# A change to a kernel

A Trainium2 kernel in raw Bass. Each change is traced through the code before it is run; then its result is given, and at the end why.

## The inputs

From the reference program:

~~~python
D_MODEL = 1024
BATCH = 1
SEQ = 512
DEPTH = 1
DEC_BATCH = 8
DEC_SEQ = 4
PAST_LEN = 2048
PAGE_SIZE = 128
HEAD_DIM = 64
D_ATT = D_MODEL
N_ATT_HEADS = D_ATT // HEAD_DIM
D_SSM = D_MODEL
N_SSM_HEADS = D_SSM // HEAD_DIM
N_SSM_GROUPS = 2
D_STATE = 128
CONV_WIDTH = 4
CONV_DIM = D_SSM + 2 * N_SSM_GROUPS * D_STATE
SSD_CHUNK = 128
D_MIX = D_ATT + D_SSM
DILATED_CONFIGS = ((128, 1), (512, 4), (2048, 16))
MAX_WINDOW = 2048
ATT_BLOCK = 128
PEER_HEADS = 8
PEER_NKEYS = 128
PEER_EXPERTS = PEER_NKEYS * PEER_NKEYS
PEER_TOPK = 16
PEER_DKEY = 256
PEER_BLOCK = 128
LN_EPS = 1e-5
RMS_EPS = 1e-5
ALPHA = (2 * DEPTH) ** 0.25
BETA = (8 * DEPTH) ** -0.25
Q_OFF = 0
K_OFF = D_ATT
V_OFF = 2 * D_ATT
Z_OFF = 3 * D_ATT
XBC_OFF = Z_OFF + D_SSM
DT_OFF = XBC_OFF + CONV_DIM
N_IN = DT_OFF + N_SSM_HEADS
kernel_name = 'hybrid_ssd_dilated_peer_step'
~~~

The reference program's inputs, by name, type and shape:

~~~text
x_prompt: float32 [1, 512, 1024]
x_sample: float32 [8, 4, 1024]
cache_k: float32 [1, 8, 2048, 16, 64]
cache_v: float32 [1, 8, 2048, 16, 64]
state_conv: float32 [1, 8, 3, 1536]
state_ssm: float32 [1, 8, 16, 64, 128]
w_in: float32 [1, 1024, 5648]
conv_w: float32 [1, 1536, 4]
conv_b: float32 [1, 1536]
dt_bias: float32 [1, 16]
a_log: float32 [1, 16]
d_skip: float32 [1, 16]
ssm_norm_g: float32 [1, 1024]
w_out: float32 [1, 2048, 1024]
ln1_g: float32 [1, 1024]
ln1_b: float32 [1, 1024]
peer_wq: float32 [1, 1024, 2048]
peer_keys: float32 [1, 2, 128, 128]
peer_u: float32 [1, 16384, 1024]
peer_v: float32 [1, 16384, 1024]
ln2_g: float32 [1, 1024]
ln2_b: float32 [1, 1024]
~~~

## The kernel

This version passes the check below. Parts that the changes do not touch are left out, as marked.

~~~python
import math
from contextlib import ExitStack
import numpy as np
import concourse.bass as bass
from concourse import mybir
F32 = mybir.dt.float32
U32 = mybir.dt.uint32
F32R = mybir.dt.float32r
I32 = mybir.dt.int32
ALU = mybir.AluOpType
ACT = mybir.ActivationFunctionType
AX = mybir.AxisListType
P = 128
D = 1024
DC = D // P
SEQ, NB, NT = 512, 8, 4
NS = NB * NT
TOK = SEQ + NS
HALF = TOK // 2
QT = SEQ // P
TILES = QT + 1
H, E = 16, 64
GR, N = 2, 128
CW = 4
XF = 12
# ... lines 26 to 28 left out
KOLD = 96
KEYS = 512 + KOLD * NT
KB = KEYS // P
KALL = KEYS + NT
# ... lines 33 to 39 left out
def rows(i):
    return P if i < QT else NS
# ... lines 42 to 50 left out
def sample_positions():
    old = (np.arange(KOLD)[:, None] * 16 + np.arange(NT)[None, :]).ravel()
# ... lines 53 to 60 left out
    same = (l // NT == i // NT) & (l < NS) & (i < NS)
# ... lines 62 to 82 left out
CONST_W = CONST_TABLE.shape[1]
class Steps:
    def __init__(self, sem):
        self.sem, self.base, self.n = sem, 0, 0
# ... lines 87 to 90 left out
    def wait(self, eng):
        eng.wait_ge(self.sem, self.base + self.n)
    def enter(self, i, per):
        self.outer, self.per = self.base + self.n, per
        self.base, self.n = self.outer + i * per, 0
    def leave(self, count):
        assert self.n == self.per, (self.n, self.per)
        self.base, self.n = self.outer + count * self.per, 0
def layer(nc, t):
    ctx = ExitStack()
    with ctx:
        def sem(name):
            return ctx.enter_context(nc.semaphore(name))
        KW = 256
        overlays = []
        def overlay(at, *dims, kind=F32):
            n = len(overlays)
            with nc.sbuf_tensor(f"under{n}", [P, int(at * KW)], F32):
                with nc.sbuf_tensor(f"overlay{n}", [P, int(np.prod(dims))], kind) as tensor:
                    overlays.append((tensor, dims))
            return shaped(tensor[:, :], dims)
        with nc.sbuf_tensor("arena", [P, 206 * KW], F32) as arena:
# ... lines 113 to 119 left out
        def cut(at, *dims):
            n = int(np.prod(dims))
            assert at * KW + n <= 206 * KW, (at, dims)
            return shaped(arena[:, int(at * KW):int(at * KW) + n], dims)
        def product(pe, out, lhs, rhs, start, stop):
            pe.matmul(out, lhs[0], rhs[0], start=start, stop=False)
            pe.matmul(out, lhs[0], rhs[1], start=False, stop=False)
            return pe.matmul(out, lhs[1], rhs[0], start=False, stop=stop)
        consts = cut(0, CONST_W)
        def const(name):
            at, w = CONST_AT[name]
            return consts[:, at:at + w]
        ident, ones = const("ident"), const("ones")
        small = lambda at, *dims: cut(6.25 + at / KW, *dims)
        qk = cut(10, 16, TOK)
# ... lines 135 to 156 stand in the diff
        dt, dA = small(108, TILES, H), small(188, TILES, H)
        tmpa, tmpb = small(268, TILES, H), small(348, TILES, H)
        nmax, den, rden = small(428, 4), small(432, 4), small(436, 4)
        negA = small(440, H)
        eacs, wend, etot = small(456, H), small(472, H), small(488, H)
        wsum = small(504, H)
# ... lines 163 to 176 stand in the diff
        staged, bias_in = sem("staged"), [sem(f"bias_in{s}") for s in range(2)]
        scores_ready, max_ready = sem("scores_ready"), sem("max_ready")
        attT_ready, attT_kept = sem("attT_ready"), sem("attT_kept")
        stores = [0]
        def store(eng, dst, src):
            eng.dma_start(dst, src).then_inc(stored, 16)
            stores[0] += 16
        block = ctx.enter_context(nc.Block())
        copied = sem("copied")
        CHUNK = (WIN - NT) * D // 16
        PIECE = CHUNK // 16
        def copy_cache(sp, side, x):
            src, dst = (("cache_k", "o_ks"), ("cache_vall", "o_vsall"))[side]
            cutout = lambda ap, lo: ap.rearrange("b s d -> b (s d)")[:, bass.ds(x * CHUNK + lo, CHUNK)]\
# ... lines 191 to 273 stand in the diff
            dve.wait_ge(consts_in, 96)
            dve.wait_ge(zeroed, 2)
            for i in range(TILES):
                r = rows(i)
                step(dve.tensor_tensor(dt[0:r, i], bank[0:r, 6, i * H:(i + 1) * H], dtb[0:r], ALU.add))
            step.wait(dve)
            after["abs"] = step(dve.scalar_tensor_tensor(tmpa, dt, -1.0, dt, ALU.mult, ALU.max))
            dve.wait_ge(dt_made, 1)
            after["u"] = step(dve.tensor_scalar(tmpb, tmpa, 1.0, None, ALU.add))
            step.wait(dve)
            after["ratio"] = step(dve.tensor_scalar(ratio, tmpb, 1.0, 1e-30, ALU.subtract, ALU.max))
            step.wait(dve)
            step(dve.reciprocal(ratio_r, ratio))
            step.wait(dve)
            step(dve.tensor_tensor(tmpa, tmpa, ratio_r, ALU.mult))
            step.wait(dve)
            dve.wait_ge(dt_made, 3)
            step(dve.tensor_tensor(tmpb, tmpb, tmpa, ALU.mult))
            step.wait(dve)
            step(dve.scalar_tensor_tensor(dt, dt, 0.0, tmpb, ALU.max, ALU.add))
            step.wait(dve)
            after["dA"] = step(dve.scalar_tensor_tensor(
                dA, dt, -1.0, negA.unsqueeze(1).to_broadcast([P, TILES, H]), ALU.mult, ALU.mult))
        def act_dt(act):
            act.wait_ge(dve_chain.sem, after["abs"])
            act.activation(tmpa, tmpa, ACT.Exp, scale=-1.0).then_inc(dt_made, 1)
# ... lines 300 to 351 stand in the diff
        s_free, exp_done, turned, pt_kept, pv_done, att_kept = (
            sem(n) for n in ("s_free", "exp_done", "turned", "pt_kept", "pv_done", "att_kept"))
        def units(pp):
# ... lines 355 to 361 stand in the diff
                for s in range(2):
                    sp.wait_ge(s_free, k * 8 + (4 * s - 4 + 2))
                    sp.dma_start(bst[:, s], t["prompt_bias"][bass.ds(k * 2 + s, 1)].rearrange("h p n -> p (h n)"))\
# ... lines 365 to 375 stand in the diff
                for s in range(2):
                    pool.wait_ge(scores_ready, k * 16 + (8 * s - 8))
                    pair(k * 2 + s, s)
# ... lines 379 to 386 stand in the diff
                    pe.wait_ge(staged, pp * 4 + (2 * s + 2))
                pe.wait_ge(s_free, u + 1)
                k = (i + 1) * P
                pe.matmul(bank[:, n % 2, 0:k], qst[E * r:E * r + E, s, i * P:(i + 1) * P], kst[E * r:E * r + E, s, 0:k],
                          start=True, stop=True).then_inc(scores_ready, 1)
            def turn(n, s, r, i, u):
                pe.wait_ge(exp_done, u + 3)
                pe.wait_ge(pt_kept, u + 1)
                for kt in range(i + 1):
                    mm = pe.transpose(bank[:, 2 + n % 2, kt * P:(kt + 1) * P], pst[:, n % 2, kt * P:(kt + 1) * P], ident)
# ... lines 397 to 421 left out
        def dve_attend(dve):
            dve.sem_inc(s_free, 2)
            dve.sem_inc(att_kept, 2)
            def bias(n, s, r, i, u):
# ... lines 426 to 430 left out
                dve.scalar_tensor_tensor(sst[:, n % 2, 0:k], bank[:, n % 2, 0:k], E ** -0.5, bst[:, r, SEQ - k:SEQ],
                                         ALU.mult, ALU.add).then_inc(s_free, 1)
                dve.wait_ge(s_free, u + 3)
                dve.tensor_reduce(nmax[:, n % 4:n % 4 + 1], sst[:, n % 2, 0:k], AX.X, ALU.max, negate=True).then_inc(max_ready, 1)
            def norm(n, s, r, i, u):
                dve.wait_ge(exp_done, u + 3)
                dve_chain(dve.reciprocal(rden[:, n % 4:n % 4 + 1], den[:, n % 4:n % 4 + 1]))
                dve_chain.wait(dve)
                dve.wait_ge(pv_done, u + 3)
                dve.tensor_scalar(att[:, i, bass.ds(pp * (4 * E) + (2 * s + r) * E, E)], bank[:, 4 + n % 2, 0:E],
                                  rden[:, n % 4:n % 4 + 1], None, ALU.mult).then_inc(att_kept, 1)
# ... lines 442 to 450 left out
        def act_attend(act):
            act.sem_inc(exp_done, 2)
            act.sem_inc(pt_kept, 2)
# ... lines 454 to 459 left out
            def keep(n, s, r, i, u):
                act.wait_ge(turned, u + 3)
                act.wait_ge(pv_done, u + 1)
                k = (i + 1) * P
                act.copy(ptst[:, n % 2, 0:k], bank[:, 2 + n % 2, 0:k]).then_inc(pt_kept, 1)
            with act.Fori(0, H // 4) as pp:
                us = list(units(pp))
                for n in range(16 + 1):
                    if n < 16:
                        exp(*us[n])
                    if n >= 1:
                        keep(*us[n - 1])
            for n in range(2 * QT):
                i, c0 = n // 2, 4 * (n % 2)
                act.wait_ge(attT_ready, n + 1)
                act.copy(mixT[:, c0:c0 + 4, i * P:(i + 1) * P], bank[:, 6 + n % 2, :].rearrange("p (c n) -> p c n", c=4)).then_inc(attT_kept, 1)
# ... lines 476 to 478 left out
        d_biased, d_max, d_exp, d_scaled, d_turned, d_kept, d_pv, d_out = (
            sem(n) for n in ("d_biased", "d_max", "d_exp", "d_scaled", "d_turned", "d_kept", "d_pv", "d_out"))
# ... lines 481 to 496 stand in the diff
                    if not (first and c < 4):
                        sp.wait_ge(k_used, b0 * DC + (c - 2 + 2 * DC))
                    s = c // 2 % 2
                    sp.dma_start(kring[:, 2 * s:2 * s + 2, 0:KEYS], t["cache_kT"][bass.ds(b0, 1), c:c + 2].rearrange("b c p n -> p (b c) n"))\
# ... lines 501 to 503 left out
            sp.wait_ge(vs_stored, 16)
            for b in range(NB):
                store(sp, t["o_ks"][b, WIN - NT:], ksam[b * NT:(b + 1) * NT])
                store(sp, t["o_vsall"][b, WIN - NT:], vz[b * NT:(b + 1) * NT, QT, 0:D])
# ... lines 508 to 515 stand in the diff
            dve.wait_ge(zeroed, 4)
            dve.wait_ge(sbias_in, 16)
            dve.sem_inc(d_biased, 1)
            dve.sem_inc(d_out, 3)
            dve.sem_inc(d_rows, 1)
            def place_q(s, b):
                dve.wait_ge(k_used, b * DC + DC)
                for r in range(2):
                    dst = qflat[s].rearrange("p (c w) -> p c w", w=72)
                    dve.tensor_copy(dst[E * r:E * r + E, :, NT * r:NT * r + NT],
                                    qk[E * r:E * r + E, 0:DC, bass.ds(b * NT + SEQ, NT)]).then_inc(qd_ready, 1)
            def soft(b):
# ... lines 528 to 531 left out
                dve.scalar_tensor_tensor(sdec[0:ROWS, KEYS:KALL], bank[0:ROWS, 2, 0:NT], E ** -0.5, sbias[0:ROWS, KEYS:KALL],
                                         ALU.mult, ALU.add).then_inc(d_biased, 1)
# ... lines 534 to 537 left out
                dve_chain.wait(dve)
                dve.tensor_scalar(pdec[0:ROWS, :], pdec[0:ROWS, :], rden[0:ROWS, 0:1], None, ALU.mult).then_inc(d_scaled, 1)
            def rows_out(b):
                dve.wait_ge(d_pv, b + 2)
                dve.wait_ge(d_back, b + 1)
                dve.tensor_copy(osb[0:HR].rearrange("p (h n) -> p h n", h=2), bank[0:HR, 6:8, :]).then_inc(d_rows, 1)
            def keep(b):
                dve.wait_ge(d_back, b + 2)
                for r in range(2):
                    src = bank[:, 3, 0:DC * TW].rearrange("p (c w) -> p c w", w=TW)
                    dve.tensor_copy(mixT[E * r:E * r + E, 0:DC, bass.ds(b * NT + SEQ, NT)],
                                    src[E * r:E * r + E, :, NT * r:NT * r + NT]).then_inc(d_out, 1)
# ... lines 550 to 569 left out
        def act_samples(act):
            act.sem_inc(d_exp, 1)
            act.sem_inc(d_kept, 1)
# ... lines 573 to 576 left out
            def keep(b):
                act.wait_ge(d_turned, b + 2)
                act.wait_ge(d_pv, b + 1)
                act_chain(act.copy(ptdec, bank[:, 4, 0:KB * ROWS].rearrange("p (k n) -> p k n", n=ROWS)))
                act.copy(ptnew[0:NT], bank[0:NT, 5, 0:ROWS]).then_inc(d_kept, 1)
            act.wait_ge(ks_turned, 1)
            act.copy(ksam[0:NS].rearrange("p (b n) -> p b n", b=2), bank[0:NS, 6:8, :]).then_inc(ks_kept, 1)
            def values_of(b0, first):
                for n, (lo, hi, dst) in enumerate(((0, 3, vring[:, 0:3]), (3, 6, vring[:, 3:6]), (6, 7, vring2))):
                    if not first:
                        act.wait_ge(v_used, b0 * KB + (hi - KB))
                    act.dma_start(dst, t["cache_v"][bass.ds(b0, 1), lo:hi].rearrange("b k p n -> p (b k) n")).then_inc(v_in[n], 16)
                if not first:
                    act.wait_ge(d_pv, b0 + 1)
                act.dma_start(vnew[0:NT], t["o_vs"][bass.ds(b0 * NT, NT)]).then_inc(vnew_in, 16)
            act.wait_ge(vs_stored, 16)
# ... lines 593 to 603 left out
        def pe_samples(pe):
            pe.sem_inc(k_used, 2 * DC)
            pe.sem_inc(d_turned, 1)
            pe.sem_inc(d_pv, 1)
            pe.sem_inc(d_back, 1)
            def scores(b, s):
                pe.wait_ge(qd_ready, b * 2 + 2)
                pe.wait_ge(d_biased, b + 1)
                for c in range(DC):
# ... lines 613 to 617 left out
                    pe.matmul(bank[0:ROWS, 1, 0:KH], lhsT, kring[:, c % 4, KH:KEYS], start=(c == 0), stop=(c == DC - 1)).then_inc(k_used, 1)
            def tail(b, s):
# ... lines 620 to 624 left out
                pe.transpose(bank[0:NT, 5, 0:ROWS], pdec[0:ROWS, KEYS:KALL], ident[0:ROWS, 0:ROWS]).then_inc(d_turned, 1)
                pe.wait_ge(d_kept, b + 2)
                pe.wait_ge(d_rows, b + 1)
                for kb in range(KB + 1):
# ... lines 629 to 636 left out
                    mm.then_inc(v_used, 1) if kb < KB else mm.then_inc(d_pv, 1)
            def turn_out(b):
                pe.wait_ge(d_rows, b + 2)
                pe.wait_ge(d_out, b * 2 + 3)
                for c in range(DC):
                    lo = c * TW - 2 * NT * (c % 4)
# ... lines 643 to 673 left out
            def wait(self, eng, i, name):
                eng.wait_ge(self.sem, self.counts[i, name])
# ... lines 676 to 690 left out
        hn_stored = [sem(f"hn_stored{s}") for s in range(2)]
        xtok, btok = cut(10, D), cut(18, GR, N)
# ... lines 693 to 702 stand in the diff
        ssq = stat[:, 0:2]
        rstd = stat[:, 2:4]
        def per_head(v, r, heads=H):
            return v.unsqueeze(2).to_broadcast([r, heads, E])
# ... lines 707 to 710 left out
        def sp_ssd(sp):
            sp.wait_ge(d_out, 3 + 2 * NB)
            sp.dma_start(normg, t["ssm_norm_g"]).then_inc(normg_in, 16)
# ... lines 714 to 726 left out
        def pool_ssd_run(pool):
            pool.wait_ge(d_out, 3 + 2 * NB)
            pool.wait_ge(dve_chain.sem, after["dA"])
            pool.memset(hT[:, 0], 0.0).then_inc(zeroed, 1)
            for i in range(TILES):
                r, sfx = rows(i), "" if i < QT else "_s"
                if i == QT:
# ... lines 734 to 736 left out
                    for g in range(GR):
                        pool_ssd.count_done(i, f"cmask{g}", pool.tensor_tensor(
                            cm[:, g], xc[:, 10 + g, SEQ:].unsqueeze(1).to_broadcast([P, NB, NS]),
                            const("seqcol").rearrange("p (b n) -> p b n", n=NS), ALU.mult))
                for q in heads4:
# ... lines 742 to 745 left out
                    pool_ssd.count_done(i, f"X{q}", pool.tensor_tensor(
                        xsb[0:r, q % 2, :, 0:r], const("tri" + sfx)[0:r, 0:r].unsqueeze(1).to_broadcast([r, 4, r]),
# ... lines 748 to 754 stand in the diff
                    pool_ssd.wait(pe, i, f"X{q}")
                    if q >= 2:
                        act_ssd.wait(pe, i, f"E{q - 2}")
                    o = bank[0:r, 4 + q % 2, 0:4 * r].rearrange("p (h n) -> p h n", n=r)
                    pe.matmul(o, ones[0:r, 0:r], xsb[0:r, q % 2, :, 0:r], start=True, stop=False)
                    pe.matmul(o, const("ntri" + sfx)[0:r, 0:r], dA[0:r, i, 4 * q:4 * q + 4].unsqueeze(2).to_broadcast([r, 4, r]),
                              start=False, stop=False)
                    pe_ssd.count_done(i, f"seg{q}", pe.matmul(o, ident[0:r, 0:r],
                                  const("hide" + sfx)[0:r, 0:r].unsqueeze(1).to_broadcast([r, 4, r]), start=False, stop=True))
# ... lines 764 to 784 left out
                if i == 0:
                    pe.wait_ge(dve_chain.sem, after["dA"])
# ... lines 787 to 804 left out
                if i < QT:
                    if i == 0:
                        pe.wait_ge(zeroed, 5)
# ... lines 808 to 881 left out
        def dve_ssd_run(dve):
            dve.wait_ge(normg_in, 16)
            dve.wait_ge(consts_in, 96)
            for i in range(TILES):
# ... lines 886 to 889 left out
                dve_chain.wait(dve)
# ... lines 891 to 911 left out
                if i < QT:
                    if i == 0:
                        dve.wait_ge(zeroed, 5)
# ... lines 915 to 991 left out
        def act_root(act, n, i):
            act.wait_ge(ln_step.sem, lnm["var", n])
            act.activation(mv[0:rows(i), n % 2, 1:2], mv[0:rows(i), n % 2, 1:2], ACT.Sqrt).then_inc(ln_root, 1)
        def sp_out(sp):
# ... lines 996 to 1000 left out
            for i in range(TILES):
                if i >= 2:
                    sp.wait_ge(ln_step.sem, lnm["sum", i - 2])
                sp.dma_start(xres[0:rows(i), i % 2], t["x"][i * P:i * P + rows(i)]).then_inc(xres_in[i % 2], 16)
# ... lines 1005 to 1037 left out
        def act_out(act):
            for i in range(TILES):
                act_root(act, i, i)
                for k in range(2):
                    act.wait_ge(h_turned, 2 * i + k + 1)
                    act.copy(h1T[:, 4 * k:4 * k + 4, i * P:i * P + rows(i)],
                             bank[:, 4 + k, :].rearrange("p (c n) -> p c n", n=P)[:, :, 0:rows(i)]).then_inc(h_keptT, 1)
# ... lines 1045 to 1050 left out
        def sp_query(sp):
# ... lines 1052 to 1055 left out
            with sp.Fori(1, QF // 4) as k:
                for s in range(4):
                    sp.wait_ge(q_ready, k * 4 + (s - 3))
                    sp.dma_start(wq[:, s], t["peer_wq"][bass.ds(k * 4 + s, 1)].rearrange("f p c n -> p (f c) n")).then_inc(wq_in[s], 16)
# ... lines 1060 to 1062 left out
        def pe_query(pe):
# ... lines 1064 to 1066 left out
            pe.sem_inc(s_ready, 2)
# ... lines 1068 to 1088 left out
        def act_query(act):
            act.sem_inc(q_kept, 2)
            with act.Fori(0, QF // 4) as k:
                for s in range(4):
# ... lines 1093 to 1095 left out
                    act.copy(qT[:, s % 2].rearrange("p (h n) -> p h n", h=2), bank[:, 2 * (s % 2):2 * (s % 2) + 2, 0:HALF]).then_inc(q_kept, 1)
        def dve_query(dve):
            dve.sem_inc(s_kept, 4)
            dve.wait_ge(sall_zeroed, 1)
            with dve.Fori(0, QF // 4) as k:
                for s in range(4):
# ... lines 1102 to 1105 left out
                    dve.tensor_copy(sall[0:NS, QT, bass.ds(f, 1)].rearrange("p o n -> p (o n)"), bank[0:NS, 5 + 2 * (s % 2), 0:P]).then_inc(s_kept, 1)
# ... lines 1107 to 1201 left out
        def sp_up(sp):
            for s in range(4):
                sp.sem_inc(a_stored[s], 16)
            for s in range(2):
                sp.sem_inc(slab_stored[s], 16)
            def fetch(a, s, first=False):
# ... lines 1208 to 1211 left out
                sp.dma_start(uraw[:, s], t["peer_u"][bass.ds(a, 1)].rearrange("a p c n -> p (a c) n")).then_inc(u_in[s], 16)
            def keep(a, s, g):
                sp.wait_ge(gelu_done, a + 3)
                sp.dma_start(t["act"][bass.ds(g, 1), :, s].rearrange("g p n -> p (g n)"), aring[:, s]).then_inc(a_stored[s], 16)
# ... lines 1216 to 1221 left out
            def keep_slab(n, s):
                sp.wait_ge(g_kept, n * GS + (GS + 2))
                sp.dma_start(t["gate"][bass.ds(n, 1)].rearrange("s p a n -> p (s a) n"), slab[s]).then_inc(slab_stored[s], 16)
# ... lines 1225 to 1239 left out
        def act_up(act):
            act.wait_ge(h_keptT, 2 * TILES)
            act.wait_ge(s_ready, QF + 2)
            for c in range(DC):
                act.copy(hh[0][:, c], h1T[:, c]).then_inc(h_hi, 1)
            act.sem_inc(ch_kept, 1)
            act.sem_inc(gelu_done, 2)
            act.sem_inc(g_kept, 2)
            def hi(a, s, q):
                act.wait_ge(u_in[s], q * 16 + 16)
                act.copy(us[0][:, s], uraw[:, s]).then_inc(u_hi, 1)
# ... lines 1251 to 1257 left out
            with act.Fori(0, TILES) as i:
                for n in range(AHEAD):
# ... lines 1260 to 1262 left out
                    if n == AHEAD - 3:
                        act.wait_ge(topk.sem, i * PER_TILE + after["shifted"])
                        act.activation(cv2, cv2, ACT.Exp).then_inc(gate_exp, 1)
                act.wait_ge(ch_turned, i + 2)
                act.copy(slotT[:, :, bass.ds(i * P, P)], bank[:, 6, 0:3 * P].rearrange("p (j n) -> p j n", j=3)).then_inc(ch_kept, 1)
# ... lines 1268 to 1283 left out
        def pool_up(pool):
            pool.sem_inc(v_lo, 4)
            for c in range(DC):
                pool.wait_ge(h_hi, c + 1)
                pool.tensor_tensor(hh[1][:, c], h1T[:, c], hh[0][:, c].bitcast(F32), ALU.subtract).then_inc(h_lo, 1)
            pool.wait_ge(h_lo, DC)
            with pool.Fori(0, PK // 4) as x:
                for s in range(4):
                    pool.wait_ge(u_hi, x * 4 + (s + 1))
                    pool.tensor_tensor(us[1][:, s], uraw[:, s], us[0][:, s].bitcast(F32), ALU.subtract).then_inc(u_lo, 1)
        def pe_up(pe):
            pe.sem_inc(ch_turned, 1)
            pe.sem_inc(g_done, 2)
# ... lines 1297 to 1326 left out
        def dve_onehots(dve):
            dve.sem_inc(weighted, 8)
# ... lines 1329 to 1348 left out
        def sp_rows(sp, x, par, k):
            a = x * 8 + (par * GRP + k)
            sp.wait_ge(v_lo, a + 1)
            sp.dma_start(vraw[:, k], t["peer_v"][bass.ds(a, 1)].rearrange("a p n -> p (a n)")).then_inc(vraw_in[k], 16)
        def sp_gelus(sp, x, par):
            g = x * 2 + par
            sp.wait_ge(weighted, g * GRP + 4)
            sp.dma_start(agrp[par], t["act"][bass.ds(g, 1)].rearrange("g p k n -> p (g k) n")).then_inc(a_in[par], 16)
# ... lines 1357 to 1384 left out
        def pool_values_lo(pool):
            pool.wait_ge(u_done, PK)
            with pool.Fori(0, PK // 8) as x:
                for j in range(8):
                    pool.wait_ge(v_hi, x * 8 + (j + 1))
                    pool.tensor_tensor(vs[1][:, j], vraw[:, j % GRP], vs[0][:, j].bitcast(F32), ALU.subtract).then_inc(v_lo, 1)
        def act_values(act):
            with act.Fori(0, GROUPS // 2) as x:
                for j in range(8):
# ... lines 1394 to 1397 left out
                    act.copy(vs[0][:, j], vraw[:, k]).then_inc(v_hi, 1)
                    act.wait_ge(weighted, x * 8 + (j + 9))
                    act.copy(ga[0][:, j], prod[:, j % 2]).then_inc(ga_hi, 1)
        def pe_values(pe):
            pe.sem_inc(vp_done, 2 * DC)
# ... lines 1403 to 1417 left out
        def dve_values(dve):
            dve.sem_inc(added, 8)
            dve.sem_inc(ga_lo, 2)
# ... lines 1421 to 1425 left out
            def weigh(g2, par, g):
                def times(k):
# ... lines 1428 to 1431 left out
                    dve.tensor_tensor(prod[:, k % 2].rearrange("p (s n) -> p s n", n=SLAB),
                                      agrp[par][:, k].rearrange("p (s n) -> p s n", n=SLAB),
                                      ggrp[par].rearrange("p (s a n) -> p s a n", a=GRP, n=SLAB)[:, :, k], ALU.mult).then_inc(weighted, 1)
                def low(k):
                    dve.wait_ge(ga_hi, g * GRP + (k + 1))
                    j = par * GRP + k
                    dve.tensor_tensor(ga[1][:, j], prod[:, k % 2], ga[0][:, j].bitcast(F32), ALU.subtract).then_inc(ga_lo, 1)
# ... lines 1439 to 1443 left out
            def add(g2, par, g):
                for c in range(DC):
# ... lines 1446 to 1448 left out
                    dve.tensor_tensor(v, v, bank[:, 2 * (c % 4):2 * (c % 4) + 2, 0:HALF], ALU.add).then_inc(added, 1)
# ... lines 1450 to 1460 left out
        def sp_final(sp):
# ... lines 1462 to 1464 left out
            for i in range(TILES):
                sp.wait_ge(ln_step.sem, lnm["out", TILES + i])
                s = (TILES + i) % 2
                sp.dma_start(t["o_y"][i * P:i * P + rows(i)], xres[0:rows(i), s]).then_inc(y_stored[s], 16)
# ... lines 1469 to 1478 left out
        def dve_final(dve):
            dve.wait_ge(ln2_in, 32)
            for i in range(TILES):
                def loaded(i=i):
# ... lines 1483 to 1485 left out
                    return h1[0:rows(i), i]
                layer_norm(dve, TILES + i, i, xres[0:rows(i), (TILES + i) % 2], lng, lnb, bank[0:rows(i), 2 * (i % 2):2 * (i % 2) + 2, :], loaded)
        def act_final(act):
            for i in range(TILES):
# ... lines 1490 to 1498 stand in the diff
            dve_out(dve)
            dve_query(dve)
            dve_topk(dve)
            dve_onehots(dve)
            dve_values(dve)
# ... lines 1504 to 1512 stand in the diff
            act_out(act)
            act_query(act)
            act_up(act)
            act_values(act)
# ... lines 1517 to 1523 stand in the diff
            pool_query(pool)
            pool_up(pool)
# ... lines 1526 to 1538 left out
        def _(sp):
# ... lines 1540 to 1550 left out
            sp.wait_ge(stored, stores[0])
def lay_out(a):
    f = {k: np.asarray(v) for k, v in a.items()}
# ... lines 1554 to 1560 stand in the diff
        "consts": CONST_TABLE,
        "x": tok,
        "xT": tok.T.reshape(DC, P, TOK).transpose(1, 0, 2),
        "w_in": blocks(qkv_z),
        "w_dt": w[:, -H:].reshape(DC, P, H).transpose(1, 0, 2),
        "state_conv": perseq(f["state_conv"][0], XF),
        "conv_w": f["conv_w"][0].reshape(XF, P, CW).transpose(1, 0, 2),
        "conv_b": f["conv_b"][0].reshape(XF, P).T,
# ... lines 1569 to 1588 left out
def kernel(**inputs):
# ... lines 1590 to 1603 left out
    ext = r["o_ext"].reshape(P, XF, NB, 7).transpose(2, 3, 1, 0).reshape(NB, 7, XF * P)
# ... lines 1605 to 1610 left out
~~~

## The check

Each version is built for the chip and then run in the instruction-level simulator with its race detector on. The run must end, and the outputs must be finite and agree with the reference within bounds. A version can fail by a data race, a semaphore race, a deadlock, NaN or inf, wrong values, a read of memory that it has not written, or a refusal by the build. The simulator fills memory that was never written with NaN and refuses most reads of bytes that still belong to an earlier tile.

## Change 1, to the kernel above

~~~diff
--- before.py
+++ after.py
@@ -135,22 +135,29 @@
         vz = cut(44, TILES, 2 * D)
         mixT = cut(84, 16, TOK)
         att = cut(101, QT, D)
-        xbc = cut(118, XF, 3 + TOK)
-        xT = cut(153, DC, TOK)
-        wslot = cut(170, 8, DC, P)
-        xc = cut(153, XF, TOK)
-        ext = cut(144, XF, NB * 7)
-        qst, kst = cut(179, 2, SEQ), cut(183, 2, SEQ)
-        bst, sst, pst, ptst = cut(187, 2, SEQ), cut(191, 2, SEQ), cut(195, 2, SEQ), cut(199, 2, SEQ)
-        kring = cut(118, 4, KALL)
-        vring = cut(179, 6, D)
+        xbc = cut(124, XF, 3 + TOK)
+        xc = xbc[:, :, 3:]
+        ext = cut(149.75, XF, NB * 7)
+        ctail = cut(152.5, XF, 3)
+        TPAD = TILES * P
+        xraw = overlay(44, DC, TOK)
+        dtw_raw, oldconv = overlay(62, DC, H), cut(64, XF, NB * 3)
+        dtw = overlay(62.5, DC, H, kind=F32R), overlay(63, DC, H, kind=F32R)
+        ratio, ratio_r = cut(66, TILES, H), cut(66.5, TILES, H)
+        xs = overlay(84, DC, TPAD, kind=F32R), overlay(104, DC, TPAD, kind=F32R)
+        nothing = overlay(67, TPAD - TOK)
+        wraw, ws = overlay(153, 4, DC, P), (overlay(169, 4, DC, P, kind=F32R), overlay(185, 4, DC, P, kind=F32R))
+        ctmp = cut(201, 2, TOK)
+        qst, kst = cut(153, 2, SEQ), cut(157, 2, SEQ)
+        bst, sst, pst, ptst = cut(161, 2, SEQ), cut(165, 2, SEQ), cut(169, 2, SEQ), cut(173, 2, SEQ)
+        kring = cut(177, 4, KALL)
+        sbias = cut(191.25, KALL)
+        vring = cut(153, 6, D)
         vring2 = cut(101, 1, D)
         vnew = cut(105, D)
         sdec, pdec = cut(109, KALL), cut(113, KALL)
-        ptdec, ptnew = cut(133, KB, 64), cut(135, 64)
-        qdiag = cut(136, 2, DC, 64)
-        sbias = cut(140, KALL)
-        ksam = cut(148, D)
+        ptdec, ptnew = cut(195, KB, 64), cut(197, 64)
+        ksam = cut(202, D)
         convw = small(0, XF, CW)
         convb = small(48, XF)
         dtb, alog, dskip = small(60, H), small(76, H), small(92, H)
@@ -163,14 +170,16 @@
         stat = small(520, 8)
         dAm, decs = small(528, NB * H), small(656, NB * H)
         bank = ctx.enter_context(nc.psum_tensor("bank", [P, 8, 512], F32))
-        consts_in, x_in, dtw_in = sem("consts_in"), sem("x_in"), sem("dtw_in")
-        w_in_slot = [sem(f"w_in_slot{s}") for s in range(4)]
-        w_in_half = [sem(f"w_in_half{s}") for s in range(2)]
+        consts_in, dtw_in = sem("consts_in"), sem("dtw_in")
+        x_in = [sem(f"x_in{s}") for s in range(2)]
+        x_hi, x_lo, x_pad = sem("x_hi"), sem("x_lo"), sem("x_pad")
+        w_raw = [sem(f"w_raw{s}") for s in range(4)]
+        w_hi, w_lo = sem("w_hi"), sem("w_lo")
         feat_ready, feat_kept = sem("feat_ready"), sem("feat_kept")
         rows_ready, rows_kept = sem("rows_ready"), sem("rows_kept")
         dt_ready, dt_made = sem("dt_ready"), sem("dt_made")
         zeroed = sem("zeroed")
-        stored, xbc_stored, vs_stored = sem("stored"), sem("xbc_stored"), sem("vs_stored")
+        stored, vs_stored = sem("stored"), sem("vs_stored")
         dve_chain = Steps(sem("dve_chain"))
         act_chain = Steps(sem("act_chain"))
         silu_done = sem("silu_done")
@@ -191,83 +200,118 @@
                 .rearrange("b (s n) -> s b n", n=PIECE)
             sp.dma_start(cutout(t[dst], 0), cutout(t[src], NT * D)).then_inc(copied, 16)
         FT = 28
+        BLOCKS = FT + 16
+        VG = 8
         def sp_project(sp):
-            sp.dma_start(consts, t["consts"]).then_inc(consts_in, 16)
-            sp.dma_start(xT, t["xT"]).then_inc(x_in, 16)
-            for s in range(4):
-                sp.dma_start(wslot[:, s], t["w_in"][s]).then_inc(w_in_slot[s], 16)
+            for s in range(2):
+                sp.dma_start(xraw[:, 4 * s:4 * s + 4], t["xT"][:, 4 * s:4 * s + 4]).then_inc(x_in[s], 16)
+            sp.dma_start(dtw_raw, t["w_dt"]).then_inc(dtw_in, 16)
+            sp.dma_start(oldconv, t["state_conv"]).then_inc(dtw_in, 16)
+            sp.wait_ge(w_lo, 4)
+            with sp.Fori(0, BLOCKS // 4) as x:
+                for s in range(4):
+                    sp.wait_ge(w_lo, x * 4 + (s + 1))
+                    sp.dma_start(wraw[:, s], t["w_in"][bass.ds(x * 4 + s, 1)].rearrange("s p c f -> p (s c) f"))\
+                        .then_inc(w_raw[s], 16)
+                copy_cache(sp, 0, x)
+        def act_consts(act):
+            act.dma_start(consts, t["consts"]).then_inc(consts_in, 16)
             for dst, name in ((convw, "conv_w"), (convb, "conv_b"), (dtb, "dt_bias"), (alog, "a_log"), (dskip, "d_skip")):
-                sp.dma_start(dst, t[name]).then_inc(consts_in, 16)
-            sp.dma_start(cut(147, DC, H), t["w_dt"]).then_inc(dtw_in, 16)
-            sp.dma_start(cut(148.5, XF, NB * 3), t["state_conv"]).then_inc(dtw_in, 16)
-            sp.dma_start(wslot[:, 4:8], t["w_in"][FT:FT + 4].rearrange("s p c f -> p s c f")).then_inc(w_in_half[1], 16)
-            with sp.Fori(1, FT // 4) as jj:
+                act.dma_start(dst, t[name]).then_inc(consts_in, 16)
+        def act_project(act):
+            for c in range(DC):
+                act.wait_ge(x_in[c // 4], 16)
+                act.copy(xs[0][:, c, 0:TOK], xraw[:, c]).then_inc(x_hi, 1)
+            act.wait_ge(dtw_in, 32)
+            act.copy(dtw[0], dtw_raw).then_inc(x_hi, 1)
+            def hi(x, s, free):
+                act.wait_ge(w_raw[s], x * 16 + 16)
+                act.wait_ge(*free)
+                act.copy(ws[0][:, s], wraw[:, s]).then_inc(w_hi, 1)
+            with act.Fori(0, 4) as x:
                 for s in range(4):
-                    sp.wait_ge(feat_ready, jj * 4 + (s - 3))
-                    sp.dma_start(wslot[:, s], t["w_in"][bass.ds(jj * 4 + s, 1)].rearrange("s p c f -> p (s c) f"))\
-                        .then_inc(w_in_slot[s], 16)
-                copy_cache(sp, 0, jj - 1)
-            for g in range(1, 4):
-                if g == 1:
-                    sp.wait_ge(feat_ready, FT)
-                else:
-                    sp.wait_ge(rows_ready, TILES * (g - 1))
-                h = (g + 1) % 2
-                sp.dma_start(wslot[:, 4 * h:4 * h + 4], t["w_in"][FT + 4 * g:FT + 4 * g + 4].rearrange("s p c f -> p s c f"))\
-                    .then_inc(w_in_half[h], 16)
-            for x in range(6, 11):
-                copy_cache(sp, 0, x)
+                    hi(x, s, (feat_ready, x * 4 + (s + 1)))
+            act_dt(act)
+            with act.Fori(0, 4) as x:
+                for s in range(4):
+                    hi(x + 4, s, (feat_ready, x * 4 + (s + 17)))
+                    if s < 3:
+                        silu(act, x * 3 + s)
+            with act.Fori(0, 3) as x:
+                for s in range(4):
+                    hi(x + 8, s, (rows_ready, x * 10 + (5 if s < 2 else 10)))
+        def pool_project(pool):
+            pool.sem_inc(w_lo, 4)
+            pool.memset(nothing, 0.0).then_inc(x_pad, 1)
+            pool.wait_ge(x_pad, 1)
+            for k in range(2):
+                pool.tensor_copy(xs[k][:, :, TOK:], nothing.unsqueeze(1).to_broadcast([P, DC, TPAD - TOK])).then_inc(x_pad, 1)
+            pool.memset(xbc[:, :, 0:3], 0.0).then_inc(zeroed, 1)
+            pool.memset(dt, 0.0).then_inc(zeroed, 1)
+            with pool.Fori(0, BLOCKS // 4) as x:
+                for s in range(4):
+                    pool.wait_ge(w_hi, x * 4 + (s + 1))
+                    pool.tensor_tensor(ws[1][:, s], wraw[:, s], ws[0][:, s].bitcast(F32), ALU.subtract).then_inc(w_lo, 1)
+        def dve_split_x(dve):
+            for c in range(DC):
+                dve.wait_ge(x_hi, c + 1)
+                dve.tensor_tensor(xs[1][:, c, 0:TOK], xraw[:, c], xs[0][:, c, 0:TOK].bitcast(F32), ALU.subtract).then_inc(x_lo, 1)
+            dve.wait_ge(x_hi, DC + 1)
+            dve.tensor_tensor(dtw[1], dtw_raw, dtw[0].bitcast(F32), ALU.subtract).then_inc(x_lo, 1)
         def pe_project(pe):
-            pe.wait_ge(consts_in, 96)
-            pe.wait_ge(x_in, 16)
-            def tile(jj, s, first):
-                j = jj * 4 + s
-                pe.wait_ge(w_in_slot[s], jj * 16 + 16)
-                if not (first and s < 2):
-                    pe.wait_ge(feat_kept, j - 1)
-                for half in range(2):
-                    for c in range(DC):
-                        mm = pe.matmul(bank[:, 2 * (s % 2) + half, 0:HALF], wslot[:, s, c],
-                                       xT[:, c, half * HALF:(half + 1) * HALF], start=(c == 0), stop=(c == DC - 1))
-                mm.then_inc(feat_ready, 1)
-            for s in range(4):
-                tile(0, s, True)
-            with pe.Fori(1, FT // 4) as jj:
-                for s in range(4):
-                    tile(jj, s, False)
-            for g in range(4):
-                half = (g + 1) % 2
-                pe.wait_ge(w_in_half[half], 16 * (g // 2 + 1))
-                for i in range(TILES):
-                    n = g * TILES + i
-                    if n >= 2:
-                        pe.wait_ge(rows_kept, n - 1)
-                    for c in range(DC):
-                        mm = pe.matmul(bank[0:rows(i), 4 + n % 2, :], xT[:, c, i * P:i * P + rows(i)],
-                                       wslot[:, 4 * half:4 * half + 4, c], start=(c == 0), stop=(c == DC - 1))
-                    mm.then_inc(rows_ready, 1)
-            pe.wait_ge(dtw_in, 32)
+            pe.sem_inc(feat_ready, 4)
+            pe.wait_ge(x_lo, DC + 1)
+            pe.wait_ge(x_pad, 3)
+            def tokens(c, i):
+                return tuple(x[:, c, i * P:(i + 1) * P] for x in xs)
             for i in range(TILES):
                 for c in range(DC):
-                    mm = pe.matmul(bank[0:rows(i), 6, i * H:(i + 1) * H], xT[:, c, i * P:i * P + rows(i)],
-                                   cut(147, DC, H)[:, c], start=(c == 0), stop=(c == DC - 1))
+                    mm = product(pe, bank[:, 6, i * H:(i + 1) * H], tokens(c, i), [w[:, c] for w in dtw], c == 0, c == DC - 1)
             mm.then_inc(dt_ready, 1)
-        def act_project(act):
-            for name, lo, n in (("qk", 0, 16), ("xbc", 16, XF)):
-                with act.Fori(0, n // 4) as jj:
-                    for s in range(4):
-                        act.wait_ge(feat_ready, jj * 4 + (lo + s + 1))
-                        j = bass.ds(jj * 4 + s, 1)
-                        dst = qk[:, j] if name == "qk" else xbc[:, j, 3:3 + TOK]
-                        act.copy(dst.rearrange("p o (h n) -> p (o h) n", h=2),
-                                 bank[:, 2 * (s % 2):2 * (s % 2) + 2, 0:HALF]).then_inc(feat_kept, 1)
+            with pe.Fori(0, FT // 4) as x:
+                for s in range(4):
+                    j = x * 4 + s
+                    pe.wait_ge(w_lo, j + 5)
+                    pe.wait_ge(feat_kept, j + 1)
+                    for half in range(2):
+                        for c in range(DC):
+                            mm = product(pe, bank[:, 2 * (s % 2) + half, 0:HALF], [w[:, s, c] for w in ws],
+                                         [v[:, c, half * HALF:(half + 1) * HALF] for v in xs], c == 0, c == DC - 1)
+                    mm.then_inc(feat_ready, 1)
+            with pe.Fori(0, VG // 2) as x:
+                for n in range(2 * TILES):
+                    s, i = n // TILES, n % TILES
+                    if i == 0:
+                        pe.wait_ge(w_lo, x * 4 + (FT + 2 * s + 6))
+                    pe.wait_ge(rows_kept, x * 10 + (n + 1))
+                    for c in range(DC):
+                        mm = product(pe, bank[:, 4 + n % 2, 0:2 * P], tokens(c, i), [w[:, 2 * s:2 * s + 2, c] for w in ws],
+                                     c == 0, c == DC - 1)
+                    mm.then_inc(rows_ready, 1)
         def dve_project(dve):
-            for n in range(4 * TILES):
-                g, i = divmod(n, TILES)
-                dve.wait_ge(rows_ready, n + 1)
-                dve.tensor_copy(vz[0:rows(i), i, g * 512:(g + 1) * 512], bank[0:rows(i), 4 + n % 2, :]).then_inc(rows_kept, 1)
+            def keep(j, s, dst):
+                dve.wait_ge(feat_ready, j + 5)
+                dve.tensor_copy(dst.rearrange("p o (h n) -> p (o h) n", h=2),
+                                bank[:, 2 * (s % 2):2 * (s % 2) + 2, 0:HALF]).then_inc(feat_kept, 1)
+            with dve.Fori(0, XF // 4) as x:
+                for s in range(4):
+                    keep(x * 4 + s, s, xbc[:, bass.ds(x * 4 + s, 1), 3:3 + TOK])
+            dve_ext(dve)
+            dve_dt(dve)
+            after["conv0"] = dve_chain.base + dve_chain.n
+            with dve.Fori(0, 4) as x:
+                dve_chain.enter(x, 3 * 2 * CW)
+                for s in range(4):
+                    keep(x * 4 + (XF + s), s, qk[:, bass.ds(x * 4 + s, 1)])
+                    if s < 3:
+                        convolve(dve, x * 3 + s, s)
+            dve_chain.leave(4)
+            with dve.Fori(0, VG // 2) as x:
+                for n in range(2 * TILES):
+                    s, i = n // TILES, n % TILES
+                    dve.wait_ge(rows_ready, x * 10 + (n + 1))
+                    dve.tensor_copy(vz[0:rows(i), i, bass.ds(x * 512 + s * 256, 256)], bank[0:rows(i), 4 + n % 2, 0:2 * P]).then_inc(rows_kept, 1)
         after = {}
-        ratio, ratio_r = cut(150, TILES, H), cut(150.5, TILES, H)
         def dve_dt(dve):
             step = dve_chain
             dve.wait_ge(dt_ready, 1)
@@ -300,52 +344,46 @@
             act.activation(negA, alog, ACT.Exp).then_inc(dt_made, 1)
             act.wait_ge(dve_chain.sem, after["ratio"])
             act.activation(tmpb, tmpb, ACT.Ln).then_inc(dt_made, 1)
-        def pool_zeros(pool):
-            pool.memset(xbc[:, :, 0:3], 0.0).then_inc(zeroed, 1)
-            pool.memset(dt, 0.0).then_inc(zeroed, 1)
-        def dve_conv(dve):
+        def dve_ext(dve):
+            extv = ext.rearrange("p f (b w) -> p f b w", w=7)
+            dve.wait_ge(feat_kept, XF + 2)
+            dve.wait_ge(dtw_in, 32)
+            dve_chain(dve.tensor_copy(extv[:, :, :, 0:3], oldconv.rearrange("p f (b w) -> p f b w", w=3)))
+            dve_chain(dve.tensor_copy(extv[:, :, :, 3:7], xbc[:, :, 3 + SEQ:].rearrange("p f (b w) -> p f b w", w=4)))
+            after["ext"] = dve_chain(dve.tensor_copy(ctail, xbc[:, :, SEQ:SEQ + 3]))
+            dve_chain.wait(dve)
+        def convolve(dve, f, n):
             step = dve_chain
             extv = ext.rearrange("p f (b w) -> p f b w", w=7)
-            dve.wait_ge(feat_kept, FT)
-            dve.wait_ge(dtw_in, 32)
-            dve.wait_ge(zeroed, 1)
-            old = cut(148.5, XF, NB * 3)
-            step(dve.tensor_copy(extv[:, :, :, 0:3], old.rearrange("p f (b w) -> p f b w", w=3)))
-            after["ext"] = step(dve.tensor_copy(extv[:, :, :, 3:7], xbc[:, :, 3 + SEQ:].rearrange("p f (b w) -> p f b w", w=4)))
-            step.wait(dve)
-            dve.wait_ge(dt_ready, 1)
-            with dve.Fori(0, XF) as f:
-                step.enter(f, 2 * CW)
-                o = bass.ds(f, 1)
-                out = xc[:, o].rearrange("p o n -> p (o n)")
-                outs = out[:, SEQ:].rearrange("p (b w) -> p b w", w=NT)
-                for k in range(CW):
-                    w = convw[:, o, k:k + 1].rearrange("p o k -> p (o k)")
-                    a = xbc[:, o, k:k + SEQ].rearrange("p o n -> p (o n)")
-                    b = extv[:, o, :, k:k + NT].rearrange("p o b w -> p (o b) w")
-                    if k == 0:
-                        step(dve.tensor_scalar(out[:, 0:SEQ], a, w, convb[:, o], ALU.mult, ALU.add))
-                        step(dve.tensor_scalar(outs, b, w, convb[:, o], ALU.mult, ALU.add))
-                    else:
-                        dve.wait_ge(step.sem, step.base + step.n - 1)
-                        step(dve.scalar_tensor_tensor(out[:, 0:SEQ], a, w, out[:, 0:SEQ], ALU.mult, ALU.add))
-                        dve.wait_ge(step.sem, step.base + step.n - 1)
-                        step(dve.scalar_tensor_tensor(outs, b, w, outs, ALU.mult, ALU.add))
-                after["conv0"] = step.outer
-            step.leave(XF)
-            after["conv"] = step.base
-        def act_conv(act):
-            with act.Fori(0, XF) as f:
-                act.wait_ge(dve_chain.sem, f * (2 * CW) + (after["conv0"] + 2 * CW))
-                v = xc[:, bass.ds(f, 1)]
-                act.activation(v, v, ACT.Silu).then_inc(silu_done, 1)
+            dve.wait_ge(silu_done, f + 1)
+            o = bass.ds(f, 1)
+            out = ctmp[:, n % 2]
+            outs = out[:, SEQ:].rearrange("p (b w) -> p b w", w=NT)
+            for k in range(CW):
+                w = convw[:, o, k:k + 1].rearrange("p o k -> p (o k)")
+                a = xbc[:, o, k:k + SEQ].rearrange("p o n -> p (o n)")
+                b = extv[:, o, :, k:k + NT].rearrange("p o b w -> p (o b) w")
+                if k == 0:
+                    step(dve.tensor_scalar(out[:, 0:SEQ], a, w, convb[:, o], ALU.mult, ALU.add))
+                    step(dve.tensor_scalar(outs, b, w, convb[:, o], ALU.mult, ALU.add))
+                else:
+                    dve.wait_ge(step.sem, step.base + (step.n - 1))
+                    step(dve.scalar_tensor_tensor(out[:, 0:SEQ], a, w, out[:, 0:SEQ], ALU.mult, ALU.add))
+                    dve.wait_ge(step.sem, step.base + (step.n - 1))
+                    step(dve.scalar_tensor_tensor(outs, b, w, outs, ALU.mult, ALU.add))
+        def silu(act, f):
+            act.wait_ge(dve_chain.sem, f * (2 * CW) + (after["conv0"] + 2 * CW))
+            n = silu_slot[0] % 3 % 2
+            silu_slot[0] += 1
+            act.activation(xc[:, bass.ds(f, 1)].rearrange("p o n -> p (o n)"), ctmp[:, n], ACT.Silu).then_inc(silu_done, 1)
+        silu_slot = [0]
         def sp_states(sp):
-            sp.wait_ge(feat_kept, FT)
+            sp.wait_ge(feat_kept, FT + 2)
             store(sp, t["o_kT"], qk[:, 8:16])
-            sp.dma_start(t["o_conv"], xbc[:, :, SEQ:SEQ + 3]).then_inc(xbc_stored, 16)
             sp.wait_ge(dve_chain.sem, after["ext"])
+            store(sp, t["o_conv"], ctail)
             store(sp, t["o_ext"], ext)
-            sp.wait_ge(rows_kept, 2 * TILES)
+            sp.wait_ge(rows_kept, 4 * TILES + 2)
             store(sp, t["o_v"].rearrange("(i p) n -> p i n", p=P), vz[:, 0:QT, 0:D])
             sp.dma_start(t["o_vs"], vz[0:NS, QT, 0:D]).then_inc(vs_stored, 16)
         UNITS = H * QT
@@ -355,7 +393,6 @@
             for n in range(16):
                 yield n, n // 8, (n // 4) % 2, n % 4, pp * 16 + n
         def sp_bias(sp):
-            sp.wait_ge(dt_ready, 1)
             for s in range(2):
                 sp.dma_start(bst[:, s], t["prompt_bias"][s]).then_inc(bias_in[s], 16)
             with sp.Fori(1, H // 2) as k:
@@ -365,11 +402,11 @@
                         .then_inc(bias_in[s], 16)
                 copy_cache(sp, 1, k - 1)
         def pool_stage(pool):
-            pool.wait_ge(dt_ready, 1)
+            pool.wait_ge(rows_ready, VG * TILES)
             def pair(p, s):
                 for dst, lo in ((qst, 0), (kst, 8)):
                     pool.tensor_copy(dst[:, s], qk[:, bass.ds(p + lo, 1), 0:SEQ].rearrange("p o n -> p (o n)")).then_inc(staged, 1)
-            pool.wait_ge(feat_kept, 16)
+            pool.wait_ge(feat_kept, FT + 2)
             for s in range(2):
                 pair(s, s)
             with pool.Fori(1, H // 4) as k:
@@ -379,8 +416,8 @@
         def pe_attend(pe):
             pe.sem_inc(turned, 2)
             pe.sem_inc(pv_done, 2)
-            pe.wait_ge(feat_kept, FT)
-            pe.wait_ge(rows_kept, 4 * TILES)
+            pe.wait_ge(feat_kept, FT + 2)
+            pe.wait_ge(rows_kept, VG * TILES + 2)
             pe.wait_ge(dve_chain.sem, after["dA"])
             def scores(n, s, r, i, u):
                 if i == 0 and r == 0:
@@ -481,16 +518,14 @@
         sbias_in, ks_turned, ks_kept = sem("sbias_in"), sem("ks_turned"), sem("ks_kept")
         ROWS = H * NT
         vslot = [vring[:, s] for s in range(6)] + [vring2[:, 0]]
-        qflat = [cut(135.25 + 2.25 * s, 9 * 64) for s in range(2)]
+        qflat = [cut(197.5 + 2.25 * s, 9 * 64) for s in range(2)]
         KH = KEYS // 2
         HR = ROWS // 2
-        osb = cut(143.75, D)
+        osb = cut(118, D)
         TW = HR + 4 * NT
         d_rows, d_back = sem("d_rows"), sem("d_back")
         def sp_samples(sp):
-            sp.wait_ge(rows_kept, 2 * TILES)
-            sp.wait_ge(silu_done, XF)
-            sp.wait_ge(xbc_stored, 16)
+            sp.wait_ge(rows_kept, VG * TILES + 2)
             sp.dma_start(sbias[0:ROWS], t["sample_bias"]).then_inc(sbias_in, 16)
             def keys_of(b0, first):
                 for c in range(0, DC, 2):
@@ -508,8 +543,7 @@
             with sp.Fori(1, NB) as b:
                 keys_of(b, False)
         def pool_qdiag0(pool):
-            pool.wait_ge(silu_done, XF)
-            pool.wait_ge(xbc_stored, 16)
+            pool.wait_ge(silu_done, XF + 1)
             for s in range(2):
                 pool.memset(qflat[s], 0.0).then_inc(zeroed, 1)
         def dve_samples(dve):
@@ -693,10 +727,10 @@
         xdt, xw = cut(20, D), cut(24, D)
         hT = cut(28, 2, D)
         yb, yu = cut(36, D), cut(40, D)
-        esb, xsb, msb = cut(118, 2, 4, P), cut(122, 2, 4, P), cut(126, 2, 4, P)
-        cbs = cut(130, GR, P)
-        normg, zs = cut(132, D), cut(136, D)
-        yo = cut(140, D)
+        esb, xsb, msb = cut(153, 2, 4, P), cut(157, 2, 4, P), cut(161, 2, 4, P)
+        cbs = cut(165, GR, P)
+        normg, zs = cut(166, D), cut(170, D)
+        yo = cut(174, D)
         h0, hn = cut(179, 2, D), cut(187, 2, D)
         cm = cut(195, GR, NB, NS)
         bm = cut(197, NB, GR * N)
@@ -748,7 +782,7 @@
                         dA[0:r, i, 4 * q:4 * q + 4].unsqueeze(2).to_broadcast([r, 4, r]), ALU.mult))
         def pe_ssd_run(pe):
             pe.wait_ge(d_out, 3 + 2 * NB)
-            pe.wait_ge(silu_done, XF)
+            pe.wait_ge(silu_done, XF + 1)
             for i in range(TILES):
                 r, sfx, c0 = rows(i), "" if i < QT else "_s", i * P
                 def seg(q):
@@ -1490,9 +1524,10 @@
                 act_root(act, TILES + i, i)
         @block.vector
         def _(dve):
+            dve.sem_inc(feat_kept, 2)
+            dve.sem_inc(rows_kept, 2)
+            dve_split_x(dve)
             dve_project(dve)
-            dve_dt(dve)
-            dve_conv(dve)
             dve_attend(dve)
             dve_samples(dve)
             dve_ssd_run(dve)
@@ -1504,9 +1539,9 @@
             dve_final(dve)
         @block.scalar
         def _(act):
+            act.sem_inc(silu_done, 1)
+            act_consts(act)
             act_project(act)
-            act_dt(act)
-            act_conv(act)
             act_attend(act)
             act_samples(act)
             act_ssd_run(act)
@@ -1517,7 +1552,7 @@
             act_final(act)
         @block.gpsimd
         def _(pool):
-            pool_zeros(pool)
+            pool_project(pool)
             pool_stage(pool)
             pool_qdiag0(pool)
             pool_ssd_run(pool)
@@ -1554,7 +1589,7 @@
     tok = np.concatenate([f["x_prompt"].reshape(SEQ, D), f["x_sample"].reshape(NS, D)], 0)
     w = f["w_in"][0]
     blocks = lambda m: m.reshape(DC, P, m.shape[1] // P, P).transpose(2, 1, 0, 3)
-    qkv_z = np.concatenate([w[:, 0:2 * D], w[:, 4 * D:4 * D + XF * P], w[:, 2 * D:4 * D]], 1)
+    qkv_z = np.concatenate([w[:, 4 * D:4 * D + XF * P], w[:, 0:2 * D], w[:, 2 * D:4 * D]], 1)
     across = lambda v: np.broadcast_to(v[None, :], (P, v.shape[0]))
     perseq = lambda m, n: m.transpose(2, 0, 1).reshape(n, P, -1).transpose(1, 0, 2)
     ins = {
~~~

### Trace

1. Hunks in order.
 - Arena map: `xbc` at 124, `xc` a view of it, `ext` 149.75, `ctail` 152.5. New overlays are `xraw` 44, `xs` 84/104, `wraw` 153, `ws` 169/185, `ctmp` 201. `qst`..`ptst` are at 153..177, `kring` 177, `sbias` 191.25, `vring` 153, `ptdec` 195, `ksam` 202.
 - Semaphores: `x_in[2]`, `x_hi`, `x_lo`, `x_pad`, `w_raw[4]`, `w_hi`, `w_lo`; `xbc_stored` goes.
 - Projection rewritten over SP, ACT, Pool, PE, DVE, with high/low F32R splits and banks 0-3, 4-5, 6.
 - `dve_conv` becomes `dve_ext`, `convolve`, `silu`. `sp_states` uses offset counts.
 - `sp_bias` loses `sp.wait_ge(dt_ready, 1)`; `pool_stage` gains `rows_ready, VG * TILES`; `pe_attend` takes offset counts.
 - `qflat` 197.5, `osb` 118; sample waits changed; SSD buffers moved to 153..178.
 - Block bodies get initial increments; `qkv_z` puts the xBC columns first.

2. Space, in KiB per partition. `xbc` is 12*547*4 = 26256 bytes, 25.64 KiB, ending at 149.64. `ext` ends at 152.375 and `ctail` at 152.64. `wraw` and each `ws` take 16: 153..169, 169..185, 185..201. `ctmp` is 4.25, ending at 205.25. `ksam` is 202..206, exactly 206*1024 = 210944 bytes, which meets the assert in `cut`. `xs` is 20 each, 84..104 and 104..124, touching but not entering `xbc`. Legal.

3. Input split. ACT copies `xraw` chunk c after `x_in[c // 4]`, DVE subtracts after `x_hi >= c + 1`, and PE waits `x_lo >= 9` and `x_pad >= 3`. Are the padded tokens 544..639 written before PE reads them? Pool memsets `nothing`, waits for it, and copies it to both `xs`; counts 2 and 3 cover both. `dtw_raw` is covered by `dtw_in >= 32`, which needs both DMAs in full.

4. Weight ring, first trips. Pool adds 4 to `w_lo`, so SP loads blocks 0..3 at once. Block 4 needs `w_lo >= 5`: block 0 has been split, so `wraw[0]` is free. ACT's block 4 needs `feat_ready >= 5`, 4 initial plus block 0. Pool's write of `ws[1]` follows `w_hi`, so it inherits that order. In the second ACT loop block 16 waits for 17, and block 31 for 12+3+17 = 32 = 4+28. In the third loop block 32 waits `rows_ready >= 5` and block 42 (x=2, s=2) waits `rows_ready >= 30`. PE's last rows wait is 12+28+2+6 = 48 = 4+44. The ring's own counts agree.

5. PSUM. Feature block j waits `feat_kept >= j + 1` with 2 initial, so block j-2 has been evacuated. Rows tile n waits `rows_kept >= x*10 + n + 1`, the same distance. The dt groups share bank 6 but run one after another, so a later `start` clears the bits of finished groups only. These reuses are ordered.

6. Can ACT, DVE and PE lock up? DVE needs `dt_made` after 12 keeps. ACT reaches `act_dt` after block 15, which needs `feat_ready` 16, PE block 11, and `feat_kept` 12: available. Afterwards `convolve(3x+s)` waits for silu 3x+s-1, and ACT reaches that silu after block 12+4x+s-1, already kept by DVE. The cycle does not close.

7. Convolution. Each of 4 trips makes 3*8 = 24 steps, matching `enter(x, 3 * 2 * CW)`. The `ctmp` slots go 0,1,0 on both engines. The back-to-back use of slot 0 at f=2, f=3 is held by `silu_done >= f + 1`. The removed `zeroed >= 1` wait is covered by `zeroed >= 2` in `dve_dt`. Silu overwrites `xbc[f]` only after all eight steps, and `ext` and `ctail` were copied before that.

8. States. `rows_kept >= 22` means 20 row tiles, x=0 and x=1, so the V columns 0..1023 are complete. This says nothing about x=2 and x=3, the Z columns. That matters for what SP issues next.

9. `sp_bias` now begins directly with `sp.dma_start(bst[:, s], t["prompt_bias"][s])`. `bst = cut(161, 2, SEQ)` covers 161..165. `wraw` slot 2 is 153+2*4 = 161..165, the same bytes. What proves that block 42 has left slot 2? The last SP weight wait is `w_lo >= 10*4 + 4 = 44`, so block 39 has been split; blocks 40..43 are then only issued. `sp_states` adds `feat_kept >= 30`, the `ext` count and `rows_kept >= 22`. ACT's read of `wraw[:, 2]` for block 42 waits `rows_ready >= 30`, and Pool's read follows it. SP can pass its 22 while `rows_ready` stands near 20.

10. Could another wait close this? The SP call list is not printed. `sp_samples` waits `rows_kept >= 42`, but its key loop needs `k_used` from PE work after attention, and attention needs `bst`, so it cannot come first. If `sp_states` came after `sp_bias`, the gate would be weaker still. `pool_stage` waits `rows_ready >= 40`, which holds Pool's writes to `qst`/`kst`, not SP's DMA. `s_free` and `scores_ready` gate only bias loads from k=1. The DMA of block 42 is not known to be complete on SP either: `w_raw[2]` is waited on by ACT alone. By the Trainium skill's DMA page, transfers from one issuing engine do not complete in issue order; even FIFO completion would order only write against write, not ACT's and Pool's later reads. The suspicion stands: a DMA write to 161..165 is unordered with the reads of the last weight block there.

11. Other overlays. `sbias`, `kring` and `vring` follow `rows_kept >= 42` or later points. `qflat` over `ws[1]` and `ctmp` follows `rows_ready >= 40` and `silu_done >= 13`. `osb` at 118..122 lies over spent `xs[1]`. `bm` at 197..205 covers part of `ksam`, whose stores signal only `stored`; its writer's lines are not printed, so it is left unjudged.

12. Weighing. The ring counts, PSUM reuse and convolution hold up. The unguarded bias load is met first: about ten row tiles of matmuls separate SP's gate from ACT's read. If the transfer lands early the Z weights are also corrupted, but the unordered access exists on every schedule and should be reported before values are compared. The forecast is a data race between the `bst` DMA and the reads of `wraw[:, 2]`.

Verdict before the run: it fails with a data race (chance of passing: 7 in 100).

### Result

The version failed with a data race.

~~~text
RaceCondition: Single-core race (core 0)
WRITE(arena) without proper synchronization with prior op WRITE(overlay7) that updates w_raw2 to 176, but this WRITE only waited on w_raw2 >= 160. Both are SDMA packets (numbered per (queue, engine) ring, over the whole run, in the order their producers registered them): prior is packets on HWDGE queue of SP (qSPDynamicHW) engines 0,1,2,3,4,5,6,7,8,9,10,11,12,13,14,15 (#56 on engine 0); current is packets on HWDGE queue of SP (qSPDynamicHW) engines 0,1,2,3,4,5,6,7,8,9,10,11,12,13,14,15 (#64 on engine 0): same ring (engine 0), but no packet from #56 up to (not including) #64 carries DMB or WB,  [cut]
Prior Instruction I-7511 :  SP DMACopy out=[dt.float32@overlay7_set+2048:[[4096, 128], [1, 1024]], R64[SP_bcreg0_lo:SP_bcreg0_hi]] in=[dt.float32@w_in_set:R[SP_tmp_7509][[1024, 128], [1, 1024]], R64[SP_bcreg0_lo:SP_bcreg0_hi]] queue=qSPDynamicHW mode=Copy oob_is_err=True cce_op=AluOpType.bypass single_packet=False ant_dge_precooked=True  update:S[w_raw2]+=16
Current Instruction I-7539 :  SP DMACopy out=[dt.float32@arena_set+41216:[[52736, 128], [1, 512]]] in=[dt.float32@prompt_bias_set:[[512, 128], [1, 512]]] queue=qSPDynamicHW mode=Copy oob_is_err=True cce_op=AluOpType.bypass single_packet=False ant_dge_precooked=True  update:S[bias_in0]+=16
~~~

## Trying a fix

Step 9 found this fault. The prior write, `overlay7` +2048, is block 42 in `wraw` slot 2, signalled by `w_raw2` 176; the current one, `arena` +41216 (161*256), is `bst[:, 0]`, covered only to 160. `sp_bias` must wait for `w_lo` 4+44, after ACT's and Pool's reads.

~~~diff
--- before.py
+++ after.py
@@ -394,4 +394,5 @@
                 yield n, n // 8, (n // 4) % 2, n % 4, pp * 16 + n
         def sp_bias(sp):
+            sp.wait_ge(w_lo, BLOCKS + 4)
             for s in range(2):
                 sp.dma_start(bst[:, s], t["prompt_bias"][s]).then_inc(bias_in[s], 16)
~~~

`w_lo` reaches 48 only after Pool has split block 43. Pool's order and its `w_hi` waits put block 42's load and both its reads before that, so both first bias loads are covered. The total is exact: 4 initial plus 44, and the last blocks need only `rows_ready` 30, which needs no bias, so no deadlock is expected. No space changes. The main doubt is a hidden fault, such as `bm` over `ksam`, whose stores signal only `stored`. Chance of passing: 76 in 100.

The patched version passed the check.

The check confirms the patch: `w_lo` at 48 proves block 42 loaded and read by ACT and Pool, so it cures the fault; it was not run on a chip. It gives up the overlap of the first bias loads with the last splits. Slot 2 needs only 47, as block 43 lies in slot 3, so the wait is one block longer than needed. The pass does not settle `bm` over `ksam` for a chip.

## Why change 1 failed

The deciding rule is in the message and on the Trainium skill's DMA page: one ring does not order a later DMA's write after an earlier DMA's write. The order can come from waiting on the first one's full completion count, directly or through a count raised after such a wait.

The old kernel computed dt after all row tiles, so `sp.wait_ge(dt_ready, 1)` covered every weight read. The change computes dt first and drops the wait; keeping it would not have helped.

The code also lets the bias land before ACT reads block 42. A chip could get wrong Z weights or bias (not run).

The trace in hindsight. The forecast was right; step 9 decided it. The message names the write against the block 42 load, which step 10 had noted as not known complete; the last step led with the reads instead, likely also unordered.

Step 10 is false in one clause: "`s_free` and `scores_ready` gate only bias loads from k=1". SP's bias loop waits on `s_free`; `scores_ready` is waited on by Pool before `pair`. Two smaller slips change nothing. Step 1 lists `ctmp` among the overlays, but it is a `cut` of the arena. In step 6 the block number 12+4x+s-1 holds for s = 1 and 2; for s = 0 the earlier silu needs only block 4x+10, which DVE has also kept.

The SP call order was not printed; step 10 argued that `sp_samples` cannot come first, and that held. Step 11 left `bm` over `ksam` unjudged; the patched version has the same layout and passed the simulator, which does not settle a chip.

To carry over. When a buffer is placed on a ring's bytes, or a producer whose count guarded it is moved earlier, recheck what each semaphore wait still proves: the ring's own last wait covers the slot's previous load, not its final load or the readers of it.
